# A change to a kernel

A Trainium2 kernel in Tile. Each change is traced through the code before it is run; then its result is given, and at the end why.

## The reference

~~~python
import jax, jax.numpy as jnp
from jax import lax
import numpy as np
D_MODEL = 1024
BATCH = 1
SEQ = 1024
DEPTH = 1
N_MEM = 256
D_MIX = D_MODEL
POOL_WIDTH = D_MIX // 2
POOL_WINDOWS = (2, 4, 8, 16)
POOL_GROUPS = len(POOL_WINDOWS)
POOL_GROUP_DIM = POOL_WIDTH // POOL_GROUPS
SGU_WIDTH = D_MIX - POOL_WIDTH
SGU_HEADS = 4
SGU_HEAD_DIM = SGU_WIDTH // SGU_HEADS
CHUNK = 128
D_IN_PROJ = POOL_WIDTH + 2 * SGU_WIDTH
XATTN_HEADS = 4
XATTN_HEAD_DIM = D_MODEL // XATTN_HEADS
D_FF = 2816
CONV_WIDTH = 3
EPS = 1e-6
kernel_name = "hybrid_pool_sgu_memxattn_convffn"
def rmsnorm(x, g):
    xf = x.astype(jnp.float32)
    y = xf * lax.rsqrt(jnp.mean(xf * xf, axis=-1, keepdims=True) + EPS)
    return (y * g.astype(jnp.float32)).astype(x.dtype)
def layernorm_nobias(x, g):
    xf = x.astype(jnp.float32)
    mu = jnp.mean(xf, axis=-1, keepdims=True)
    xc = xf - mu
    y = xc * lax.rsqrt(jnp.mean(xc * xc, axis=-1, keepdims=True) + EPS)
    return (y * g.astype(jnp.float32)).astype(x.dtype)
def pool_mixer(p, pool_w, pool_scale):
    B, S, _ = p.shape
    pf = p.astype(jnp.float32)
    c = jnp.pad(jnp.cumsum(pf, axis=1), ((0, 0), (1, 0), (0, 0)))
    t = jnp.arange(S)
    diffs = []
    for gi, win in enumerate(POOL_WINDOWS):
        sl = slice(gi * POOL_GROUP_DIM, (gi + 1) * POOL_GROUP_DIM)
        cg = c[..., sl]
        prev = jnp.pad(cg, ((0, 0), (win - 1, 0), (0, 0)))[:, :S]
        count = jnp.minimum(t + 1, win).astype(jnp.float32)[None, :, None]
        diffs.append((cg[:, 1:] - prev) / count - pf[..., sl])
    d = jnp.stack(diffs, axis=2).astype(p.dtype)
    y = jnp.einsum('bsgc,gcd->bsgd', d, pool_w).reshape(B, S, POOL_WIDTH)
    return y * pool_scale
def sgu_mixer(u, v, sgu_g, sgu_w, sgu_b):
    B, S, _ = u.shape
    vn = layernorm_nobias(v, sgu_g)
    vc = vn.reshape(B, S // CHUNK, CHUNK, SGU_HEADS, SGU_HEAD_DIM)
    mask = jnp.tril(jnp.ones((CHUNK, CHUNK), dtype=bool))
    w_masked = jnp.where(mask[None], sgu_w, jnp.zeros_like(sgu_w))
    z = jnp.einsum('hts,bnshd->bnthd', w_masked, vc) + sgu_b.T[:, :, None]
    return u * z.reshape(B, S, SGU_WIDTH)
def mem_cross_attention(xn, mem, mem_g, wq, wk, wv, wo):
    B, S, _ = xn.shape
    memn = rmsnorm(mem, mem_g)
    q = (xn @ wq).reshape(B, S, XATTN_HEADS, XATTN_HEAD_DIM)
    k = (memn @ wk).reshape(B, N_MEM, XATTN_HEADS, XATTN_HEAD_DIM)
    v = (memn @ wv).reshape(B, N_MEM, XATTN_HEADS, XATTN_HEAD_DIM)
    s = jnp.einsum('bshd,bmhd->bhsm', q, k).astype(jnp.float32) * (XATTN_HEAD_DIM ** -0.5)
    pr = jax.nn.softmax(s, axis=-1).astype(v.dtype)
    o = jnp.einsum('bhsm,bmhd->bshd', pr, v).reshape(B, S, D_MODEL)
    return o @ wo
def conv_ffn(xn, w_up, conv_w, conv_b, w_down):
    S = xn.shape[1]
    h = xn @ w_up
    hp = jnp.pad(h, ((0, 0), (CONV_WIDTH - 1, 0), (0, 0)))
    hc = conv_b + sum(conv_w[k] * hp[:, k:k + S] for k in range(CONV_WIDTH))
    gate, val = jnp.split(hc, 2, axis=-1)
    return (jax.nn.silu(gate) * val) @ w_down
def setup_inputs(seed: int = 0) -> dict:
    key = jax.random.key(seed)
    ks = jax.random.split(key, 24)
    f32 = jnp.float32
    n = lambda k, shape, s: (jax.random.normal(k, shape, f32) * s)
    gain = lambda k, shape: 1.0 + 0.05 * jax.random.normal(k, shape, f32)
    L = DEPTH
    return {
        "x": jax.random.normal(ks[0], (BATCH, SEQ, D_MODEL), f32),
        "mem": jax.random.normal(ks[1], (BATCH, N_MEM, D_MODEL), f32),
        "norm_mix_g": gain(ks[2], (L, D_MODEL)),
        "w_in": n(ks[3], (L, D_MODEL, D_IN_PROJ), D_MODEL ** -0.5),
        "pool_w": n(ks[4], (L, POOL_GROUPS, POOL_GROUP_DIM, POOL_GROUP_DIM), POOL_GROUP_DIM ** -0.5),
        "pool_scale": 1.0 + 0.1 * jax.random.normal(ks[5], (L, POOL_WIDTH), f32),
        "sgu_g": gain(ks[6], (L, SGU_WIDTH)),
        "sgu_w": n(ks[7], (L, SGU_HEADS, CHUNK, CHUNK), CHUNK ** -0.5),
        "sgu_b": 1.0 + 0.05 * jax.random.normal(ks[8], (L, SGU_HEADS, CHUNK), f32),
        "w_out": n(ks[9], (L, D_MIX, D_MODEL), D_MIX ** -0.5),
        "norm_xattn_g": gain(ks[10], (L, D_MODEL)),
        "mem_norm_g": gain(ks[11], (L, D_MODEL)),
        "wq": n(ks[12], (L, D_MODEL, D_MODEL), D_MODEL ** -0.5),
        "wk": n(ks[13], (L, D_MODEL, D_MODEL), D_MODEL ** -0.5),
        "wv": n(ks[14], (L, D_MODEL, D_MODEL), D_MODEL ** -0.5),
        "wo": n(ks[15], (L, D_MODEL, D_MODEL), D_MODEL ** -0.5),
        "norm_ffn_g": gain(ks[16], (L, D_MODEL)),
        "w_up": n(ks[17], (L, D_MODEL, 2 * D_FF), D_MODEL ** -0.5),
        "conv_w": n(ks[18], (L, CONV_WIDTH, 2 * D_FF), CONV_WIDTH ** -0.5),
        "conv_b": n(ks[19], (L, 2 * D_FF), 0.02),
        "w_down": n(ks[20], (L, D_FF, D_MODEL), D_FF ** -0.5),
        "final_norm_g": gain(ks[21], (D_MODEL,)),
    }
def reference(x, mem, norm_mix_g, w_in, pool_w, pool_scale, sgu_g, sgu_w, sgu_b, w_out,
              norm_xattn_g, mem_norm_g, wq, wk, wv, wo,
              norm_ffn_g, w_up, conv_w, conv_b, w_down, final_norm_g):
    h = x
    for l in range(DEPTH):
        xn = rmsnorm(h, norm_mix_g[l])
        proj = xn @ w_in[l]
        p = proj[..., :POOL_WIDTH]
        uv = jax.nn.gelu(proj[..., POOL_WIDTH:], approximate=False)
        u, v = uv[..., :SGU_WIDTH], uv[..., SGU_WIDTH:]
        y_pool = pool_mixer(p, pool_w[l], pool_scale[l])
        y_sgu = sgu_mixer(u, v, sgu_g[l], sgu_w[l], sgu_b[l])
        h = h + jnp.concatenate([y_pool, y_sgu], axis=-1) @ w_out[l]
        xn = rmsnorm(h, norm_xattn_g[l])
        h = h + mem_cross_attention(xn, mem, mem_norm_g[l], wq[l], wk[l], wv[l], wo[l])
        xn = rmsnorm(h, norm_ffn_g[l])
        h = h + conv_ffn(xn, w_up[l], conv_w[l], conv_b[l], w_down[l])
    return rmsnorm(h, final_norm_g)
_drawn_inputs = setup_inputs
def setup_inputs(seed=0):
    import zlib
    import numpy as np
    out = dict(_drawn_inputs(seed))
    spreads = {}
    factors = {'sgu_g': 4.086,
     'sgu_b': 3.144,
     'norm_xattn_g': 8.0,
     'mem_norm_g': 8.0,
     'conv_b': 27.457,
     'norm_ffn_g': 8.0}
    for name, (base, spread) in spreads.items():
        noise = np.random.default_rng([zlib.crc32(name.encode()), seed]).standard_normal(out[name].shape)
        drawn = base * np.exp(spread * noise) if base else spread * noise
        out[name] = __import__('jax').numpy.asarray(drawn.astype(out[name].dtype))
    for name, factor in factors.items():
        out[name] = (out[name] * factor).astype(out[name].dtype)
    return out
~~~

## The kernel

This version passes the check below. Lines that stand in the diff are not repeated here, as marked.

~~~python
from contextlib import ExitStack
import concourse.bass as bass
import concourse.tile as tile
from concourse import mybir
from concourse.masks import make_identity
from concourse._compat import with_exitstack
F32 = mybir.dt.float32
F32R = mybir.dt.float32r
AF = mybir.ActivationFunctionType
ALU = mybir.AluOpType
AX = mybir.AxisListType
ET = mybir.EngineType
P = 128
D = 1024
S = 1024
M = 256
NT = S // P
KT = D // P
DFF = 2816
NF = DFF // P
EPS = 1e-6
WINDOWS = (2, 4, 8, 16)
NPAR = 8 * 4 + 4 + 4 + 44 * 4
@with_exitstack
# ... lines 25 to 31 stand in the diff
    res = [pool.tile([P, D], F32, name=f"res{i}") for i in range(NT)]
    rawb = [pool.tile([P, 1024], F32, name=f"raw{i}") for i in range(2)]
    wb = [pool.tile([P, 1024], F32R, name=f"wb{i}") for i in range(4)]
    tb = [None] * 4
    ident = pool.tile([P, P], F32, name="ident")
    ones = pool.tile([P, P], F32, name="ones")
    par = pool.tile([P, NPAR], F32, name="par")
    small = pool.tile([P, 192], F32, name="small")
    keep = pool.tile([P, 32], F32, name="keep")
    mhalf = pool.tile([P, 1], F32, name="mhalf")
    inv = pool.tile([P, 16], F32, name="inv")
    def renew_half(i, h, dt):
        hslot[i, h] = pool.tile([P, 1024], dt, tag=f"h{i}_{h}", name=f"h{i}_{h}")
    def renew_temp(i, dt):
        tb[i] = pool.tile([P, 1024], dt, tag=f"tb{i}", name=f"tb{i}")
    def renew_misc(dt):
        return pool.tile([P, 1024], dt, tag="misc", name="misc")
    def half(i, h):
        if i < 12:
            return slot[i][:, h * 1024 : (h + 1) * 1024]
        return hslot[i, h]
    def quarter(s, k):
        return half(s, k % 4 // 2)[:, k % 2 * 512 : k % 2 * 512 + 512]
    for i in range(12, 16):
        for h in range(2):
            renew_half(i, h, F32)
    for i in range(4):
        renew_temp(i, F32)
    misc = renew_misc(F32R)
    def f32(ap):
        return ap.bitcast(F32)
    def big():
        return psum.tile([P, 1024], F32, tag="big", name="big")
    def sm():
        return psum.tile([P, 512], F32, tag="sm", name="sm", bufs=4)
    pg1, pgm, pg2, pg2s = (par[:, 8 * i : 8 * i + 8] for i in range(4))
    psg = par[:, 32:36]
    pps = par[:, 36:40]
    pconv = par[:, 40:216].rearrange("p (f c) -> p f c", c=4)
    nsmall = [0]
    def tiny(n=1):
        if nsmall[0] + n > 192:
            nsmall[0] = 0
        i = nsmall[0]
        nsmall[0] += n
        return small[:, i : i + n]
    raws = [list(rawb)]
    nraw = [0]
    def raw():
        r = raws[0][nraw[0] % len(raws[0])]
        nraw[0] += 1
        return r
    nw = [0]
    def wpair():
        i = nw[0] % 2
        nw[0] += 1
        return wb[2 * i], wb[2 * i + 1]
    nt = [0]
    trange = [[0, 1, 2, 3]]
    def temp():
# ... lines 92 to 103 stand in the diff
        if scale is None:
            nc.scalar.copy(hi, src)
            nc.vector.tensor_tensor(lo, src, f32(hi), ALU.subtract)
        else:
            nc.scalar.activation(hi, src, AF.Copy, scale=scale)
            nc.vector.scalar_tensor_tensor(lo, src, scale, f32(hi), ALU.mult, ALU.subtract)
    def load(dst, src):
        nc.sync.dma_start(dst, src)
    def rstd_row(src, r, junk=None):
        ss, v = tiny(), tiny()
        nc.scalar.activation(temp() if junk is None else junk, src, AF.Square, accum_out=ss)
# ... lines 115 to 131 stand in the diff
        return v(4 * t + k // 4), v(4 * t + 2 + k // 4)
    vw = lambda k: tuple(slot[s + k // 4].rearrange("p (k n) -> p k n", k=4)[:, k % 4] for s in (8, 10))
    raws[0] = [half(s, h) for s in (12, 13, 14, 15) for h in (0, 1)] + list(rawb)
    def xload(t, kp):
        r = raw().rearrange("p (k n) -> p k n", k=2)
        load(r, a["xT"][t, kp])
        return r
    def xsplit(t, kp, r):
        for j in range(2):
            k = 2 * kp + j
            hi, lo = xT(t, k)
            split(r[:, j], hi, lo, pg1[:, k : k + 1])
    def vsplit(kp, r):
        for j in range(2):
            hi, lo = vw(2 * kp + j)
            split(r[:, j], hi, lo)
    rx, rv = [], []
    for kp in range(4):
        rx.append(xload(0, kp))
        r = raw().rearrange("p (k n) -> p k n", k=2)
        load(r, a["w_v"][kp])
        rv.append(r)
    load(par[:, 24:NPAR], a["params"][:, 24:NPAR])
    for i in range(4):
        load(res[i], a["x"][i])
    rxb = [xload(1, 0), xload(1, 1)]
    for kp in range(4):
        xsplit(0, kp, rx[kp])
        vsplit(kp, rv[kp])
    rxb += [xload(1, 2), xload(1, 3)]
    for i in range(4, 8):
        load(res[i], a["x"][i])
    raws[0] = list(rawb)
    nraw[0] = 0
    vps = [sm() for _ in range(4)]
    for k in range(KT):
        wh, wl = vw(k)
        xh, xl = xT(0, k)
        for t in range(4):
            c = slice(t * P, (t + 1) * P)
            mm3(vps[t], xh[:, c], xl[:, c], wh, wl, k == 0, k == KT - 1)
    rstd1 = [rstd_row(res[i], keep[:, i : i + 1]) for i in range(4)]
    for kp in range(4):
        xsplit(1, kp, rxb[kp])
    rstd1 += [rstd_row(res[i], keep[:, i : i + 1]) for i in range(4, 8)]
    vn = [quarter(12 + i // 4, i) for i in range(8)]
    def v_norm(i, ps):
        nc.scalar.activation(vn[i], ps, AF.Gelu, scale=rstd1[i])
        st, mv, vr, rs = tiny(6), tiny(2), tiny(), tiny()
        nc.vector.bn_stats(st, vn[i])
        nc.vector.bn_aggr(mv, st)
        nc.vector.tensor_scalar(vr, mv[:, 1:2], EPS, None, ALU.add)
        nc.gpsimd.tensor_tensor(rs, vr, mhalf, ALU.pow)
        nc.vector.tensor_scalar(vn[i], vn[i], mv[:, 0:1], rs, ALU.subtract, ALU.mult)
    for i in range(4):
        v_norm(i, vps[i])
    sgw = half(14, 0)[:, 0:512].rearrange("p (h t) -> p h t", h=4)
    sgb = half(14, 0)[:, 512:1024]
    load(sgw, a["sgu_w"])
    load(sgb, a["sgu_b"].broadcast_to([P, 512]))
    nc.gpsimd.affine_select(
        out=sgw, in_=sgw, pattern=[[0, 4], [1, P]], compare_op=ALU.is_ge, fill=0.0, base=0, channel_multiplier=-1
    )
    for i in range(4, 8, 2):
        b = big()
        for j in range(2):
            c = slice((i + j - 4) * P, (i + j - 3) * P)
            for k in range(KT):
                xh, xl = xT(1, k)
# ... lines 201 to 216 stand in the diff
        s = 12 if c >= 2 else 14
        return half(s, c % 2), half(s + 1, c % 2)
    def in_proj(m):
        wh, wl = stream(a["w_pu"][m], 8)
        b = big()
        for t in range(2):
            for k in range(KT):
# ... lines 224 to 231 stand in the diff
        z = temp()
        for q in range(2):
            zp = sm()
            for j in range(4):
                c = 4 * q + j
                mm(zp[:, j * P : (j + 1) * P], vn[c][:, h * P : (h + 1) * P], sgw[:, h], True, True)
            nc.vector.scalar_tensor_tensor(
                z[:, q * 512 : (q + 1) * 512].rearrange("p (c t) -> p c t", c=4),
                zp.rearrange("p (c t) -> p c t", c=4),
                psg[:, h : h + 1],
                sgb[:, h * P : (h + 1) * P].rearrange("p (o t) -> p o t", o=1).broadcast_to([P, 4, P]),
                ALU.mult,
                ALU.add,
            )
        nc.vector.tensor_tensor(z, z, u, ALU.mult)
        split(z, *yT(4 + h))
    plw = misc.rearrange("p (s g d) -> p s g d", s=2, g=4)
    r = raw()
    load(r[:, :512], a["pool_w"])
    split(r[:, :512], misc[:, :512], misc[:, 512:])
    def window(g, b):
        win = WINDOWS[g]
        p = tb[1]
        nc.vector.tensor_tensor(p, b, R, ALU.mult)
        src, w, n = p, 1, 0
        bufs = yT(g)
        while w < win:
            dst = bufs[n % 2]
            nc.gpsimd.tensor_copy(dst[:, :w], src[:, :w])
            nc.vector.tensor_tensor(dst[:, w:], src[:, w:], src[:, : S - w], ALU.add)
            src, w, n = dst, 2 * w, n + 1
        e = win - 1
        nc.vector.tensor_tensor(src[:, :e], src[:, :e], inv[:, :e], ALU.mult)
        nc.vector.tensor_tensor(src[:, :e], src[:, :e], p[:, :e], ALU.subtract)
        nc.vector.scalar_tensor_tensor(src[:, e:], src[:, e:], 1.0 / win, p[:, e:], ALU.mult, ALU.subtract)
        split(src, tb[2], tb[3])
    def pool_out(g):
        s = 12 if g >= 2 else 14
        renew_half(s, g % 2, F32R)
        renew_half(s + 1, g % 2, F32R)
        b = big()
        for t in range(2):
            c = slice(t * 512, (t + 1) * 512)
            mm3(b[:, c], plw[:, 0, g], plw[:, 1, g], tb[2][:, c], tb[3][:, c], True, True)
        split(b, *yT(g), pps[:, g : g + 1])
    def wo_at(n, c):
        i = (c + 4) % 8
        v = lambda s: slot[s].rearrange("p (k n) -> p k n", k=4)[:, i % 4]
        return v(4 * n + i // 4), v(4 * n + 2 + i // 4)
    def wo_load(n, kp):
        r = raw()
        load(r.rearrange("p (k n) -> p k n", k=2), a["w_out"][n, kp])
        i = (2 * kp + 4) % 8
        split(r, half(4 * n + i // 4, (i % 4) // 2), half(4 * n + 2 + i // 4, (i % 4) // 2))
    renew_temp(2, F32R)
    renew_temp(3, F32R)
    pending = None
    for g in (3, 2, 1, 0):
        b = in_proj(4 + (3 - g))
        if g == 0:
            for kp in (2, 3, 0, 1):
                wo_load(0, kp)
        if pending is not None:
            pool_out(pending)
        window(g, b)
        pending = g
    def add_res(i, n, ps):
        r = res[i][:, n * 512 : (n + 1) * 512]
        nc.vector.tensor_tensor(r, r, ps, ALU.add)
    def mix_out(ps, n, i, cs, start, stop):
        c_ = slice(i * P, (i + 1) * P)
        for c in cs:
            yh, yl = yT(c)
            wh, wl = wo_at(n, c)
            mm3(ps, yh[:, c_], yl[:, c_], wh, wl, start and c == cs[0], stop and c == cs[-1])
    sgu_c, pool_c = (4, 5, 6, 7), (3, 2, 1, 0)
    first = [sm() for _ in range(4)]
    for i in range(4):
        mix_out(first[i], 0, i, sgu_c, True, False)
    pool_out(0)
    renew_temp(2, F32)
    renew_temp(3, F32)
    misc = renew_misc(F32)
    trange[0] = [0, 1, 2, 3]
    for i in range(4):
        mix_out(first[i], 0, i, pool_c, False, True)
        add_res(i, 0, first[i])
    for kp in (2, 3, 0, 1):
        wo_load(1, kp)
    for i in range(4, 8):
        ps = sm()
        mix_out(ps, 0, i, sgu_c + pool_c, True, True)
        add_res(i, 0, ps)
    memT = [slot[s].rearrange("p (k m) -> p k m", k=8) for s in (0, 1)]
    kT = [slot[s].rearrange("p (k m) -> p k m", k=8) for s in (2, 3)]
    vT = [slot[s].rearrange("p (k m) -> p k m", k=8) for s in (4, 5)]
    Rm = misc[:, :256]
    def mem_prepare():
        for q in range(2):
            r = raw().rearrange("p (k m) -> p k m", k=4)
            load(r, a["memT"][:, 4 * q : 4 * q + 4])
# ... lines 333 to 345 stand in the diff
    rstd2 = []
    for i in range(8):
        ps = sm()
# ... lines 349 to 358 stand in the diff
            for j in range(2):
                wh, wl = stream(w[2 * q + j], 8)
                for k in range(KT):
                    mm3(b[:, j * M : (j + 1) * M], wh[:, k], wl[:, k], memT[0][:, k], memT[1][:, k], k == 0, k == KT - 1)
            t = temp()[:, :512]
            nc.vector.tensor_tensor(
                t.rearrange("p (j m) -> p j m", j=2),
                b.rearrange("p (j m) -> p j m", j=2),
                Rm.rearrange("p (o m) -> p o m", o=1).broadcast_to([P, 2, M]),
                ALU.mult,
            )
            t = t.rearrange("p (j m) -> p j m", j=2)
# ... lines 371 to 387 stand in the diff
        for q in range(2):
            b = sm()
            for j in range(4):
                k = 4 * q + j
                transpose(b[:, j * P : (j + 1) * P], src[:, k * P : (k + 1) * P])
            b = b.rearrange("p (k t) -> p k t", k=4)
            split(b, hi[:, 4 * q : 4 * q + 4], lo[:, 4 * q : 4 * q + 4])
    x2 = {}
    def x2_turn(i):
        t = temp()
        nc.vector.tensor_scalar(t, res[i], rstd2[i], None, ALU.mult)
# ... lines 399 to 404 stand in the diff
        xh, xl = x2.pop(i)
        for n in range(2):
            c = slice(n * 512, (n + 1) * 512)
            for k in range(KT):
                ah, al = Aw(k)
                mm3(b[:, c], xh[:, k], xl[:, k], ah[:, c], al[:, c], k == 0, k == KT - 1)
        nm, sums, rc = tiny(4), tiny(4), tiny(4)
        nc.vector.tensor_reduce(nm, b.rearrange("p (h m) -> p h m", h=4), AX.X, ALU.max, negate=True)
        p = temp()
        for h in range(4):
            c = slice(h * M, (h + 1) * M)
            nc.scalar.activation(p[:, c], b[:, c], AF.Exp, bias=nm[:, h : h + 1], accum_out=sums[:, h : h + 1])
        nc.vector.reciprocal(rc, sums)
        p3 = p.rearrange("p (h m) -> p h m", h=4)
        nc.vector.tensor_tensor(
            p3, p3, rc.rearrange("p (h o) -> p h o", o=1).broadcast_to([P, 4, M]), ALU.mult
        )
# ... lines 422 to 428 stand in the diff
        if i + 2 < 8:
            x2_turn(i + 2)
        if 1 <= i < 7:
            p_turn(i - 1)
    def B_at(n, hm):
        if n == 0:
            s = (10, 11) if hm < 4 else (12, 13)
        else:
# ... lines 437 to 443 stand in the diff
            for j in range(2):
                mm3(b, vT[0][:, 2 * h + j, c], vT[1][:, 2 * h + j, c], wh[:, j], wl[:, j], j == 0, j == 1)
            split(b, *B_at(n, 2 * h + mt))
    B_head(0, 0)
    p_turn(6)
    B_head(0, 1)
    B_head(0, 2)
    p_turn(7)
    B_head(0, 3)
    def attn_out(n, i):
        b = sm()
        ph, pl = PT(i)
        for hm in range(8):
            bh, bl = B_at(n, hm)
            mm3(b, ph[:, hm], pl[:, hm], bh, bl, hm == 0, hm == 7)
        add_res(i, n, b)
    for i in range(8):
        if i == 7:
            B_head(1, 0)
            B_head(1, 1)
# ... lines 464 to 476 stand in the diff
        r = rstd_row(res[i], keep[:, i : i + 1], t)
        nc.vector.scalar_tensor_tensor(t, res[i], r, g3, ALU.mult, ALU.mult)
        xs[i] = t
    def x3_turn(i):
        src = xs.pop(i)
        c = slice((i % 4) * P, (i % 4 + 1) * P)
        for q in range(2):
            b = sm()
            for j in range(4):
# ... lines 486 to 575 stand in the diff
    col = lambda v: np.asarray(v).reshape(-1, P).T
    w_in, conv_w, conv_b = (np.asarray(v)[0] for v in (w_in, conv_w, conv_b))
    x, mem = np.asarray(x)[0], np.asarray(mem)[0]
    cols = lambda w: w.reshape(8, P, -1, P).transpose(2, 1, 0, 3)
    w_p = cols(w_in[:, :512])
    conv = np.stack([conv_w[0], conv_w[1], conv_w[2], conv_b], axis=-1)
    g2 = col(norm_xattn_g[0])
    return {
        "params": np.concatenate(
            [col(norm_mix_g[0]), col(mem_norm_g[0]), g2, g2, col(sgu_g[0]), col(pool_scale[0]),
             conv.reshape(44, P, 4).transpose(1, 0, 2).reshape(P, 176)], axis=1),
        "x": x.reshape(8, P, D),
        "xT": x.T.reshape(4, 2, P, 2, 512).transpose(3, 0, 2, 1, 4),
        "w_v": w_in[:, 1024:].reshape(4, 2, P, 512).transpose(0, 2, 1, 3),
        "w_pu": np.concatenate([cols(w_in[:, 512:1024]), w_p[::-1]], axis=0),
        "pool_w": np.asarray(pool_w)[0].transpose(1, 0, 2).reshape(P, 512),
        "sgu_w": np.asarray(sgu_w)[0].transpose(2, 0, 1),
        "sgu_b": np.asarray(sgu_b)[0].reshape(1, 512),
        "w_out": np.asarray(w_out)[0].reshape(4, 2, P, 2, 512).transpose(3, 0, 2, 1, 4),
        "memT": mem.T.reshape(8, P, M).transpose(1, 0, 2),
        "mem": mem.reshape(2, P, D),
        "wk": cols(np.asarray(wk)[0]),
        "wv": cols(np.asarray(wv)[0]),
        "wqT": cols(np.asarray(wq)[0].T),
        "wo": np.asarray(wo)[0].reshape(4, 2, P, 2, 512).transpose(3, 0, 2, 1, 4),
        "g3": np.asarray(norm_ffn_g)[0].reshape(1, D),
        "w_up": cols(np.asarray(w_up)[0]),
        "w_down": np.asarray(w_down)[0].reshape(NF, P, D),
        "gF": np.asarray(final_norm_g).reshape(1, D),
    }
def kernel(**inputs):
    import numpy as _np
    import concourse.bacc as _bacc
    import concourse.tile as _tile
    from concourse.bass_utils import run_bass_kernel_spmd as _run
    nc = _bacc.Bacc("TRN2", target_bir_lowering=False, num_devices=1)
    arrays, aps = {}, {}
    for name, v in _layout(**inputs).items():
        v = _np.ascontiguousarray(v)
        arrays[f"in_{name}_dram"] = v
        aps[name] = nc.dram_tensor(f"in_{name}_dram", v.shape, mybir.dt.from_np(v.dtype), kind="ExternalInput").ap()
    out = nc.dram_tensor("out_0_dram", (S, D), F32, kind="ExternalOutput").ap()
    with _tile.TileContext(nc) as tc:
        kernel_body(tc, aps, out)
    r = _run(nc, [arrays], core_ids=[0])
    return r.results[0]["out_0_dram"].reshape(1, S, D)
~~~

## The check

Each version is built for the chip and then run in the instruction-level simulator with its race detector on. The run must end, and the outputs must be finite and agree with the reference within bounds. A version can fail by a data race, a semaphore race, a deadlock, NaN or inf, wrong values, a read of memory that it has not written, or a refusal by the build. The simulator fills memory that was never written with NaN and refuses most reads of bytes that still belong to an earlier tile. Tile gives a tile its slot at its first write; tiles of one tag take their slots in the order in which the code first writes them, while other ready work may be reordered; a deadlock over slots is found when the kernel is built.

## Change 1, to the kernel above

~~~diff
--- before.py
+++ after.py
@@ -25,7 +25,10 @@
 def kernel_body(ctx: ExitStack, tc: tile.TileContext, a, out: bass.AP):
     nc = tc.nc
     pool = ctx.enter_context(tc.tile_pool(name="sb", bufs=1))
-    psum = ctx.enter_context(tc.tile_pool(name="ps", bufs=2, space=bass.MemoryType.PSUM))
+    ps_attn = ExitStack()
+    psum = ps_attn.enter_context(
+        tc.tile_pool(name="ps", bufs=2, space=bass.MemoryType.PSUM, reuse_waits="tile")
+    )
     ctx.enter_context(tc.manual_schedule(engines={ET.PE, ET.SP}))
     slot = [pool.tile([P, 2048], F32R, name=f"slot{i}") for i in range(12)]
     hslot = {}
@@ -92,12 +95,12 @@
         t = tb[trange[0][nt[0] % len(trange[0])]]
         nt[0] += 1
         return t
-    def mm(o, l, r, start, stop):
-        i = nc.tensor.matmul(o, l, r, start=start, stop=stop)
-    def mm3(o, lh, ll, rh, rl, start, stop):
-        mm(o, lh, rh, start, False)
-        mm(o, lh, rl, False, False)
-        mm(o, ll, rh, False, stop)
+    def mm(o, l, r, start, stop, more=False):
+        i = nc.tensor.matmul(o, l, r, start=start, stop=stop, skip_group_check=more)
+    def mm3(o, lh, ll, rh, rl, start, stop, more=False):
+        mm(o, lh, rh, start, False, more)
+        mm(o, lh, rl, False, False, more)
+        mm(o, ll, rh, False, stop, more)
     def transpose(o, i_):
         i = nc.tensor.transpose(o, i_, ident)
     def split(src, hi, lo, scale=None):
@@ -115,17 +118,24 @@
         nc.vector.tensor_scalar(v, ss, 1.0 / D, EPS, ALU.mult, ALU.add)
         nc.gpsimd.tensor_tensor(r, v, mhalf, ALU.pow)
         return r
-    def stream(src_ap, k):
+    def stream(src_ap, k, parts=1):
         r = raw()
         load(r.rearrange("p (k n) -> p k n", k=k), src_ap)
         hi, lo = wpair()
-        split(r, hi, lo)
+        with tc.high_priority():
+            for q in range(parts):
+                c = slice(q * 1024 // parts, (q + 1) * 1024 // parts)
+                split(r[:, c], hi[:, c], lo[:, c])
         return (hi.rearrange("p (k n) -> p k n", k=k), lo.rearrange("p (k n) -> p k n", k=k))
     nc.vector.memset(mhalf, -0.5)
     for i in range(15):
         nc.gpsimd.memset(inv[:, i : i + 1], 1.0 / (i + 1))
     nc.gpsimd.memset(ones, 1.0)
     make_identity(nc, ident)
+    warm = sm()
+    for _ in range(8):
+        mm(warm[:, :P], ones, ones, True, True)
+    nc.scalar.copy(tb[0][:, :1], ones[:, :1])
     load(par[:, 0:24], a["params"][:, 0:24])
     def xT(t, k):
         v = lambda s: slot[s].rearrange("p (k n) -> p k n", k=4)[:, k % 4]
@@ -201,16 +211,6 @@
                 mm3(b[:, j * 512 : (j + 1) * 512], xh[:, c], xl[:, c], *vw(k), k == 0, k == KT - 1)
         for j in range(2):
             v_norm(i + j, b[:, j * 512 : (j + 1) * 512])
-    R = tb[0]
-    trange[0] = [1, 2, 3]
-    for h in range(2):
-        b = sm()
-        for j in range(4):
-            i = 4 * h + j
-            d = temp()[:, :P]
-            nc.vector.tensor_scalar(d, ident, rstd1[i], None, ALU.mult)
-            mm(b[:, j * P : (j + 1) * P], ones, d, True, True)
-        nc.vector.tensor_copy(R[:, h * 512 : (h + 1) * 512], b)
     def yT(c):
         if c >= 4:
             return half(8 + (c - 4) // 2, c % 2), half(10 + (c - 4) // 2, c % 2)
@@ -224,8 +224,19 @@
                 xh, xl = xT(t, k)
                 mm3(b[:, t * 512 : (t + 1) * 512], wh[:, k], wl[:, k], xh, xl, k == 0, k == KT - 1)
         return b
+    trange[0] = [1, 2, 3]
     for h in range(4):
         b = in_proj(h)
+        if h == 0:
+            R, dg = tb[0], temp()
+            for q in range(2):
+                rp = sm()
+                for j in range(4):
+                    i = 4 * q + j
+                    d = dg[:, i * P : (i + 1) * P]
+                    nc.vector.tensor_scalar(d, ident, rstd1[i], None, ALU.mult)
+                    mm(rp[:, j * P : (j + 1) * P], ones, d, True, True)
+                nc.vector.tensor_copy(R[:, q * 512 : (q + 1) * 512], rp)
         u = temp()
         nc.vector.tensor_tensor(u, b, R, ALU.mult)
         nc.scalar.activation(u, u, AF.Gelu)
@@ -333,13 +344,15 @@
             for j in range(4):
                 k = 4 * q + j
                 split(r[:, j], memT[0][:, k], memT[1][:, k], pgm[:, k : k + 1])
-        b = sm()
         for q in range(2):
             r = raw()
             load(r, a["mem"][q])
-            rs = rstd_row(r, keep[:, 8 + q : 9 + q])
+            rstd_row(r, keep[:, 8 + q : 9 + q])
+    def mem_row():
+        b = sm()
+        for q in range(2):
             d = temp()[:, :P]
-            nc.vector.tensor_scalar(d, ident, rs, None, ALU.mult)
+            nc.vector.tensor_scalar(d, ident, keep[:, 8 + q : 9 + q], None, ALU.mult)
             mm(b[:, q * P : (q + 1) * P], ones, d, True, True)
         nc.vector.tensor_copy(Rm, b[:, :256])
     nc.vector.tensor_scalar(pg2s, pg2, 1.0 / 16, None, ALU.mult)
@@ -349,10 +362,13 @@
         mix_out(ps, 1, i, sgu_c + pool_c, True, True)
         add_res(i, 1, ps)
         rstd2.append(rstd_row(res[i], keep[:, 16 + i : 17 + i]))
+        if i == 1:
+            mem_prepare()
         if i == 6:
-            mem_prepare()
-    raws[0] = list(rawb)
+            mem_row()
+    raws[0] = rawb + [tb[2], tb[3]]
     nraw[0] = 0
+    trange[0] = [0, 1]
     def mem_proj(w, dst):
         for q in range(4):
             b = sm()
@@ -371,17 +387,6 @@
             split(t, dst[0][:, 2 * q : 2 * q + 2], dst[1][:, 2 * q : 2 * q + 2])
     mem_proj(a["wk"], kT)
     mem_proj(a["wv"], vT)
-    Aw = lambda dt: (half(8 + dt // 2, dt % 2), half(12 + dt // 2, dt % 2))
-    for dt in range(KT):
-        wh, wl = stream(a["wqT"][dt], 8)
-        b = big()
-        for h in range(4):
-            for j in range(2):
-                k = 2 * h + j
-                mm3(b[:, h * M : (h + 1) * M], wh[:, k], wl[:, k], kT[0][:, k], kT[1][:, k], j == 0, j == 1)
-        split(b, *Aw(dt), pg2s[:, dt : dt + 1])
-    raws[0] = list(rawb)
-    nraw[0] = 0
     pt_slots = ((6, 7), (0, 1), (2, 3), (8, 9))
     PT = lambda i: tuple(half(s, i % 2).rearrange("p (k t) -> p k t", k=8) for s in pt_slots[i // 2])
     def turn(src, hi, lo):
@@ -399,6 +404,22 @@
         hi, lo = wpair()
         x2[i] = tuple(w.rearrange("p (k t) -> p k t", k=8) for w in (hi, lo))
         turn(t, *x2[i])
+    def streams_done():
+        x2_turn(0)
+        raws[0] = list(rawb)
+        nraw[0] = 0
+        trange[0] = [0, 1, 2, 3]
+    Aw = lambda dt: (half(8 + dt // 2, dt % 2), half(12 + dt // 2, dt % 2))
+    for dt in range(KT):
+        if dt == KT - 1:
+            streams_done()
+        wh, wl = stream(a["wqT"][dt], 8)
+        b = big()
+        for h in range(4):
+            for j in range(2):
+                k = 2 * h + j
+                mm3(b[:, h * M : (h + 1) * M], wh[:, k], wl[:, k], kT[0][:, k], kT[1][:, k], j == 0, j == 1)
+        split(b, *Aw(dt), pg2s[:, dt : dt + 1])
     pr = {}
     def scores(i):
         b = big()
@@ -422,7 +443,6 @@
         pr[i] = p
     def p_turn(i):
         turn(pr.pop(i), *PT(i))
-    x2_turn(0)
     x2_turn(1)
     for i in range(8):
         scores(i)
@@ -437,7 +457,7 @@
             s = (14, 15) if hm < 4 else (12, 13)
         return tuple(quarter(x, hm) for x in s)
     def B_head(n, h):
-        wh, wl = stream(a["wo"][n, h], 2)
+        wh, wl = stream(a["wo"][n, h], 2, 2)
         for mt in range(2):
             b = sm()
             c = slice(mt * P, (mt + 1) * P)
@@ -464,13 +484,15 @@
         attn_out(0, i)
     B_head(1, 2)
     B_head(1, 3)
-    x3_slots = (((4, 5), (10, 11)), ((6, 7), (0, 1)))
-    def x3(t, k):
+    blk = {"B11": (4, 10), "B21": (5, 11), "B12": (0, 1), "B22": (6, 7),
+           "T1": (2, 3), "T2": (8, 9), "T3": (12, 13), "T4": (14, 1)}
+    def xb(name, k):
         return tuple(
-            slot[x3_slots[t][s][k // 4]].rearrange("p (k n) -> p k n", k=4)[:, k % 4] for s in range(2)
+            quarter(s, k) if s >= 12 else slot[s].rearrange("p (k n) -> p k n", k=4)[:, k] for s in blk[name]
         )
     g3 = misc
     load(g3, a["g3"].broadcast_to([P, D]))
+    trange[0] = [0, 1, 2]
     xs = {}
     def norm3(i):
         t = temp()
@@ -486,90 +508,296 @@
                 k = 4 * q + j
                 transpose(b[:, j * P : (j + 1) * P], src[:, k * P : (k + 1) * P])
             hi, lo = (
-                slot[x3_slots[i // 4][s][q]].rearrange("p (k n) -> p k n", k=4)[:, :, c] for s in range(2)
+                slot[s].rearrange("p (k n) -> p k n", k=4)[:, :, c] for s in blk[f"B{q + 1}{i // 4 + 1}"]
             )
             split(b.rearrange("p (k t) -> p k t", k=4), hi, lo)
     for i in range(8):
         attn_out(1, i)
-        norm3(i)
         if i >= 2:
             x3_turn(i - 2)
-    def up(b, w, t):
-        for k in range(KT):
-            xh, xl = x3(t, k)
-            mm3(b[:, t * 512 : (t + 1) * 512], w[0][:, k], w[1][:, k], xh, xl, k == 0, k == KT - 1)
-    def conv(b, f):
-        c = lambda j: pconv[:, f, j : j + 1]
-        t = temp()
-        nc.scalar.activation(t, b, AF.Identity, bias=c(3), scale=c(2))
-        nc.vector.scalar_tensor_tensor(t[:, 1:], b[:, : S - 1], c(1), t[:, 1:], ALU.mult, ALU.add)
-        nc.vector.scalar_tensor_tensor(t[:, 2:], b[:, : S - 2], c(0), t[:, 2:], ALU.mult, ALU.add)
-        return t
-    act = lambda f: tuple(half(s + 2 * (f // 2 % 2), f % 2) for s in (12, 13))
-    wd_slots = ((2, 3), (8, 9))
-    wd = lambda f: tuple(half(s, f % 2) for s in wd_slots[f // 2 % 2])
-    def glu(gb, vb, f):
-        tg = conv(gb, f)
-        nc.scalar.activation(tg, tg, AF.Silu)
-        tv = conv(vb, NF + f)
-        nc.vector.tensor_tensor(tg, tg, tv, ALU.mult)
-        split(tg, *act(f))
-    def wd_load(f):
-        r = raw()
-        load(r, a["w_down"][f])
-        split(r, *wd(f))
-    def down(i, n, fs):
-        b = sm()
-        down_part(b, i, n, fs, True, True)
-        add_res(i, n, b)
-    def down_part(b, i, n, fs, start, stop):
-        c, cn = slice(i * P, (i + 1) * P), slice(n * 512, (n + 1) * 512)
-        for f in fs:
-            ah, al = act(f)
-            wh, wl = wd(f)
-            mm3(b, ah[:, c], al[:, c], wh[:, cn], wl[:, cn], start and f == fs[0], stop and f == fs[-1])
-    gF = misc
-    for f in range(NF):
-        wg = stream(a["w_up"][f], 8)
-        wv_ = stream(a["w_up"][NF + f], 8)
-        gb, vb = big(), big()
-        if f == 0:
-            up(gb, wg, 0)
-            x3_turn(6)
-            up(vb, wv_, 0)
-            x3_turn(7)
-            up(gb, wg, 1)
-            up(vb, wv_, 1)
-            load(gF, a["gF"].broadcast_to([P, D]))
+        norm3(i)
+    NC = NF // 2
+    ring = [rawb[0][:, :512], rawb[0][:, 512:], rawb[1][:, :512], rawb[1][:, 512:], misc[:, :512]]
+    rA11, rA21, rA22, rA12, rS1 = ring
+    wd_raw = misc[:, 512:]
+    ps_attn.close()
+    psum = ctx.enter_context(
+        tc.tile_pool(name="ps2", bufs=4, space=bass.MemoryType.PSUM, reuse_waits="tile")
+    )
+    bank = [psum.tile([P, 512], F32, tag=f"bank{q}", name=f"bank{q}", bufs=1) for q in range(4)]
+    sg = [[tb[f][:, t * 512 : (t + 1) * 512] for t in range(2)] for f in range(2)]
+    tvs = [tb[2][:, t * 512 : (t + 1) * 512] for t in range(2)]
+    ntv = [0]
+    def hl(t):
+        return t[:, :512], t[:, 512:]
+    def blk4(ap):
+        return ap.rearrange("p (k f) -> p k f", k=4)
+    def load_pair(kind, c):
+        f0, f1 = (kind * NF + 2 * c + j for j in range(2))
+        load(blk4(rA11), a["w_up"][f0, :, 0:4])
+        load(blk4(rA21), a["w_up"][f1, :, 0:4])
+        load(blk4(rA22), a["w_up"][f1, :, 4:8])
+        load(blk4(rA12), a["w_up"][f0, :, 4:8])
+    def product(o, w, name, start=True, stop=True, more=False):
+        wh, wl = (blk4(x) for x in hl(w))
+        for k in range(4):
+            xh, xl = xb(name, k)
+            mm3(o, wh[:, k], wl[:, k], xh, xl, start and k == 0, stop and k == 3, more)
+    edge = {}
+    def conv(src, f, t, kind, j):
+        c = lambda q: pconv[:, f, q : q + 1]
+        o = tvs[ntv[0] % 2]
+        ntv[0] += 1
+        stt = nc.vector.scalar_tensor_tensor
+        nc.scalar.activation(o, src, AF.Identity, bias=c(3), scale=c(2))
+        stt(o[:, 1:], src[:, :511], c(1), o[:, 1:], ALU.mult, ALU.add)
+        stt(o[:, 2:], src[:, :510], c(0), o[:, 2:], ALU.mult, ALU.add)
+        if t == 0:
+            edge[kind, j] = tiny(2)
+            nc.vector.tensor_copy(edge[kind, j], src[:, 510:512])
         else:
-            up(gb, wg, 0)
-            up(gb, wg, 1)
-            up(vb, wv_, 0)
-            up(vb, wv_, 1)
-        wd_load(f)
-        glu(gb, vb, f)
-        if f % 2 == 1 and 3 <= f < NF - 1:
-            for i in range(8):
-                for n in range(2):
-                    down(i, n, (f - 3, f - 2))
-    def final(i):
-        o = temp()
-        r = rstd_row(res[i], keep[:, 16 + i : 17 + i], o)
-        nc.vector.scalar_tensor_tensor(o, res[i], r, gF, ALU.mult, ALU.mult)
-        nc.sync.dma_start(out[i * P : (i + 1) * P, :], o)
-    last = (NF - 4, NF - 3, NF - 2, NF - 1)
-    bs = [sm() for _ in range(4)]
-    for j in range(4):
-        down_part(bs[j], j // 2, j % 2, last[:2], True, False)
-    for j in range(4):
-        down_part(bs[j], j // 2, j % 2, last[2:], False, True)
-        add_res(j // 2, j % 2, bs[j])
-        if j % 2:
-            final(j // 2)
-    for i in range(2, 8):
+            e = edge.pop((kind, j))
+            stt(o[:, 0:2], e, c(0), o[:, 0:2], ALU.mult, ALU.add)
+            stt(o[:, 0:1], e[:, 1:2], c(1), o[:, 0:1], ALU.mult, ALU.add)
+        if kind == 0:
+            nc.scalar.activation(sg[j][t], o, AF.Silu)
+        else:
+            nc.vector.tensor_tensor(sg[j][t], sg[j][t], o, ALU.mult)
+    def act_at(c, j, t, lo_tiles=None):
+        q = 2 * j + t
+        if c == NC - 1:
+            return (slot[4][:, q * 512 : (q + 1) * 512], slot[10][:, q * 512 : (q + 1) * 512])
+        return slot[0][:, q * 512 : (q + 1) * 512], half(15, j)[:, t * 512 : (t + 1) * 512]
+    def act_split(c, j, t):
+        split(sg[j][t], *act_at(c, j, t))
+    wdp = {}
+    nwd = [0]
+    def wd_load(c, q):
+        load(wd_raw, a["w_down"][2 * c + q % 2, :, q // 2 * 512 : (q // 2 + 1) * 512])
+    def wd_split(c, q):
+        if c == NC - 1:
+            wdp[c, q] = tuple(slot[s][:, q * 512 : (q + 1) * 512] for s in (5, 11))
+        else:
+            wdp[c, q] = hl((wb[2], wb[3], tb[3])[nwd[0] % 3])
+            nwd[0] += 1
+        split(wd_raw, *wdp[c, q])
+    todo = []
+    ready = {}
+    nprep = [0]
+    def prepare():
+        if nprep[0] >= len(todo):
+            return
+        kind, c, q = todo[nprep[0]]
+        w = wb[nprep[0] % 2]
+        ready[kind, c, q] = w
+        nprep[0] += 1
+        sub = lambda o, x, y: nc.vector.tensor_tensor(o, x, y, ALU.subtract)
+        with tc.high_priority():
+            if q == 0:
+                load_pair(kind, c)
+            split((rA11, rA12, rA11, rA21, rS1, rA22, rA12)[q], *hl(w))
+            if q == 0:
+                nc.vector.tensor_tensor(rS1, rA21, rA22, ALU.add)
+                sub(rA21, rA11, rA21)
+                sub(rA11, rS1, rA11)
+            if q == 1:
+                sub(rA12, rA12, rA11)
+    def pair(kind, c, X, Z, Y, V, between=None):
+        f0, f1 = (kind * NF + 2 * c + j for j in range(2))
+        name = "G" if kind == 0 else "V"
+        if kind == 0:
+            c11, c21, c22 = sg[0][0], sg[1][0], sg[1][1]
+        else:
+            renew_half(15, 0, F32)
+            renew_half(15, 1, F32)
+            c11, c21, c22 = half(15, 0)[:, :512], half(15, 1)[:, :512], half(15, 1)[:, 512:]
+        add = lambda o, x: nc.vector.tensor_tensor(o, o, x, ALU.add)
+        def go(q, o, xname, start=True, stop=True):
+            product(o, ready.pop((kind, c, q)), xname, start, stop, not start)
+            prepare()
+        def finish(j, t):
+            if kind == 1:
+                act_split(c, j, t)
+        go(0, X, "B11", True, True)
+        nc.scalar.copy(c11, X)
+        go(1, Z, "B21")
+        add(c11, Z)
+        conv(c11, f0, 0, kind, 0)
+        if kind == 1:
+            renew_half(15, 0, F32R)
+        finish(0, 0)
+        go(2, X, "T2", False)
+        nc.scalar.copy(c21, X)
+        go(3, Y, "T3")
+        go(4, X, "T1", False)
+        nc.scalar.copy(c22, X)
+        add(c22, Y)
+        add(c21, Y)
+        go(5, V, "T4")
+        add(c21, V)
+        conv(c21, f1, 0, kind, 1)
+        conv(c22, f1, 1, kind, 1)
+        if kind == 1:
+            renew_half(15, 1, F32R)
+        finish(1, 0)
+        finish(1, 1)
+        go(6, X, "B22", False)
+        conv(X, f0, 1, kind, 0)
+        finish(0, 1)
+    def down_part(b, c, i, q, start, stop):
+        j, cols = q % 2, slice(i % 4 * P, (i % 4 + 1) * P)
+        ah, al = act_at(c, j, i // 4)
+        wh, wl = wdp[c, q]
+        mm3(b, ah[:, cols], al[:, cols], wh, wl, start, stop)
+    def add_high(i, n, b):
+        with tc.high_priority():
+            add_res(i, n, b)
+    def down(c):
+        bs = {}
+        def part(i, n, j):
+            if j == 0:
+                bs[i] = sm()
+            down_part(bs[i], c, i, 2 * n + j, j == 0, j == 1)
+            if j == 1:
+                add_high(i, n, bs.pop(i))
+        for i in range(6):
+            part(i, 0, 0)
+            part(i, 0, 1)
+        part(6, 0, 0)
+        part(7, 0, 0)
+        with tc.high_priority():
+            wd_split(c, 3)
+        part(6, 0, 1)
+        part(7, 0, 1)
+        part(0, 1, 0)
+        part(1, 1, 0)
+        part(0, 1, 1)
+        part(1, 1, 1)
+        for i in range(2, 8):
+            part(i, 1, 0)
+            part(i, 1, 1)
+    for c in range(NC):
+        for kind in range(2):
+            if c:
+                todo += [(kind, c, q) for q in range(7)]
+    tt = nc.vector.tensor_tensor
+    def combine(h):
+        c = slice(h * 256, (h + 1) * 256)
+        for k in range(4):
+            (b11h, b11l), (b12h, b12l), (b22h, b22l) = (
+                tuple(f32(x)[:, c] for x in xb(n, k)) for n in ("B11", "B12", "B22")
+            )
+            u, t1, t2, t3 = (tb[3][:, q * 256 : (q + 1) * 256] for q in range(4))
+            tt(u, b12h, b12l, ALU.add)
+            tt(t1, u, b11h, ALU.subtract)
+            tt(t1, t1, b11l, ALU.subtract)
+            tt(t2, b22h, t1, ALU.subtract)
+            tt(t2, t2, b22l, ALU.add)
+            split(t2, *(x[:, c] for x in xb("T2", k)))
+            tt(t3, b22h, u, ALU.subtract)
+            tt(t3, t3, b22l, ALU.add)
+            split(t3, *(x[:, c] for x in xb("T3", k)))
+            split(t1, *(x[:, c] for x in xb("T1", k)))
+    wA11, wA12, wA21, wA22 = wb
+    def plain(o, t, wa, wc):
+        product(o, wa, f"B1{t + 1}", True, False)
+        product(o, wc, f"B2{t + 1}", False)
+    def load_plain(kind):
+        load_pair(kind, 0)
+        for r, w in ((rA11, wA11), (rA12, wA12), (rA21, wA21), (rA22, wA22)):
+            split(r, *hl(w))
+    load_plain(0)
+    plain(bank[0], 0, wA11, wA12)
+    combine(0)
+    with tc.high_priority():
+        x3_turn(6)
+        x3_turn(7)
+    plain(bank[1], 0, wA21, wA22)
+    plain(bank[2], 1, wA11, wA12)
+    plain(bank[3], 1, wA21, wA22)
+    with tc.high_priority():
+        load_plain(1)
+    val = [sm() for _ in range(4)]
+    plain(val[2], 1, wA11, wA12)
+    plain(val[3], 1, wA21, wA22)
+    plain(val[0], 0, wA11, wA12)
+    plain(val[1], 0, wA21, wA22)
+    prepare()
+    prepare()
+    combine(1)
+    for b, f, t in ((0, 0, 0), (2, 0, 1), (1, 1, 0), (3, 1, 1)):
+        conv(bank[b], f, t, 0, f)
+    conv(val[0], NF, 0, 1, 0)
+    act_split(0, 0, 0)
+    conv(val[1], NF + 1, 0, 1, 1)
+    act_split(0, 1, 0)
+    for k in range(4):
+        (b21h, b21l), (t2h, t2l) = (tuple(f32(x) for x in xb(n, k)) for n in ("B21", "T2"))
+        t4 = tb[3][:, k % 2 * 512 : k % 2 * 512 + 512]
+        nc.gpsimd.tensor_tensor(t4, b21h, t2h, ALU.subtract)
+        nc.gpsimd.tensor_tensor(t4, t4, t2l, ALU.subtract)
+        nc.gpsimd.tensor_tensor(t4, t4, b21l, ALU.add)
+        split(t4, *xb("T4", k))
+    renew_temp(3, F32R)
+    for f in range(2):
+        conv(val[2 + f], NF + f, 1, 1, f)
+        act_split(0, f, 1)
+    rot = 0
+    for c in range(NC):
+        if c:
+            pair(0, c, *(bank[(rot + q) % 4] for q in range(4)))
+            rot += 1
+            down(c - 1)
+        for q in range(3 if c < NC - 1 else 0):
+            wd_load(c, q)
+            wd_split(c, q)
+        if c < NC - 1:
+            wd_load(c, 3)
+        if c:
+            with tc.high_priority() if c == NC - 1 else ExitStack():
+                pair(1, c, *(bank[(rot + q) % 4] for q in range(4)))
+            rot += 1
+    for q in range(4):
+        wd_load(NC - 1, q)
+        wd_split(NC - 1, q)
+    gF = rawb[0]
+    load(gF, a["gF"].broadcast_to([P, D]))
+    outs = [tb[0], tb[1], tb[2], rawb[1]]
+    sums = {}
+    def final(i, n):
+        c = slice(n * 512, (n + 1) * 512)
+        o, ss = outs[i % 4], tiny()
+        nc.scalar.activation(o[:, c], res[i][:, c], AF.Square, accum_out=ss)
+        if n == 0:
+            sums[i] = tiny()
+            nc.vector.tensor_scalar(sums[i], ss, D * EPS, None, ALU.add)
+            return
+        v, r = tiny(), tiny()
+        nc.vector.tensor_scalar(v, ss, sums.pop(i), 1.0 / D, ALU.add, ALU.mult)
+        nc.gpsimd.tensor_tensor(r, v, mhalf, ALU.pow)
+        for q in range(2):
+            c = slice(q * 512, (q + 1) * 512)
+            nc.vector.scalar_tensor_tensor(o[:, c], res[i][:, c], r, gF[:, c], ALU.mult, ALU.mult)
+            nc.sync.dma_start(out[i * P : (i + 1) * P, c], o[:, c])
+    c = NC - 1
+    bs = [sm() for _ in range(4)] + [bank[(rot + q) % 4] for q in range(4)]
+    for q in range(7):
+        down_part(bs[q], c, q // 2, 2 * (q % 2), True, False)
+    for i in range(8):
         for n in range(2):
-            down(i, n, last)
-        final(i)
+            if i < 4:
+                b = bs[2 * i + n]
+            else:
+                b = sm()
+            if i > 3 or (i, n) == (3, 1):
+                down_part(b, c, i, 2 * n, True, False)
+            down_part(b, c, i, 2 * n + 1, False, True)
+            add_high(i, n, b)
+            if i < 4:
+                final(i, n)
+            else:
+                with tc.high_priority():
+                    final(i, n)
 def _layout(x, mem, norm_mix_g, w_in, pool_w, pool_scale, sgu_g, sgu_w, sgu_b, w_out, norm_xattn_g, mem_norm_g,
             wq, wk, wv, wo, norm_ffn_g, w_up, conv_w, conv_b, w_down, final_norm_g):
     import numpy as np
~~~

### Trace

1. Hunks in order.
 - Pools: the PSUM pool moves into `ps_attn` with `reuse_waits="tile"`.
 - `mm`/`mm3`: `more` is passed as `skip_group_check`.
 - `stream`: the split runs at high priority, in `parts` pieces.
 - Warm-up: 8 matmuls on an `sm` tile, plus a one-column copy to `tb[0]`.
 - R: its construction moves inside `h == 0`.
 - Memory: `mem_prepare` runs at i == 1, and the new `mem_row` at i == 6.
 - Streams: `raws` gains `tb[2]`, `tb[3]`, and `trange` becomes [0, 1].
 - Query fold: the `wqT` loop moves below `x2_turn`. `streams_done()` runs at dt == 7, and `x2_turn(0)` moves into it.
 - `B_head` splits in two parts.
 - FFN: rewritten with blocks B/T, seven products per pair, `bank[0..3]`, `sm` tiles from pool `ps2`, new conv edges, down projection and final norm.

2. PSUM space. The old pool holds `big` at 2 x 4 KiB and `sm` at 4 x 2 KiB, which is 16 KiB. The new pool has four `bank` tags at 2 KiB with bufs=1, and `sm` with bufs=4, again 16 KiB. `ps_attn.close()` comes before `ps2` is opened. `sm()` reads the rebound name `psum`, so `x3_turn(6)` and `x3_turn(7)` allocate from `ps2`. Space closes.

3. Warm-up. `nc.gpsimd.memset(ones, 1.0)` writes all of `ones` before `mm(warm[:, :P], ones, ones, True, True)`. Nothing reads `warm`. Closed by the memset.

4. R. Is a temp reused too soon? `dg = temp()` takes one of tb 1..3, and its eight slices of 128 fill the 1024 columns. `u` and `z` take the other two. The two `rp` tiles are copied into halves of `tb[0]`, which `trange` [1, 2, 3] excludes. R precedes its first reader, `nc.vector.tensor_tensor(u, b, R, ALU.mult)`. Closed.

5. `mem_prepare` at i == 1. It writes slots 0 and 1. `wo_at(0, c)` used slots 0..3 in the n = 0 loops, already traced, and the n = 1 loop reads slots 4..7. `keep[:, 8:10]` is written there and read in `mem_row`; rstd2 uses `keep[:, 16:24]`. `Rm` is filled at i == 6, before `mem_proj`. Closed.

6. Streams now also load into `tb[2]` and `tb[3]`. They are F32 since `renew_temp(2, F32)` and `renew_temp(3, F32)`. `mem_proj` takes temps from tb 0 and 1 only. No overlap.

7. The `wpair` rotation around `streams_done`. `wpair` is unchanged: `i = nw[0] % 2`, then `nw[0] += 1`, returning `wb[2 * i], wb[2 * i + 1]`. There are only two pairs. Call the counter n on entry to dt == 7.
 - `streams_done()` calls `x2_turn(0)`, whose `hi, lo = wpair()` takes pair n % 2. `x2[0]` is made of views of that pair.
 - `stream(a["wqT"][7], 8)` then takes pair (n + 1) % 2.
 - After the loop, `x2_turn(1)` takes pair (n + 2) % 2, which equals n % 2.
 
 Question: does `scores(0)` read `x2[0]` before `x2_turn(1)` overwrites it? The printed order is `x2_turn(1)`, then `for i in range(8): scores(i)`. So `x2_turn(1)` comes first, and `x2[0]` and `x2[1]` are views of the same two `wb` tiles.

8. Could the parity be rescued? Concretely, if `x2_turn(0)` takes wb[0], wb[1], then `wqT[7]` takes wb[2], wb[3] and `x2_turn(1)` takes wb[0], wb[1] again. `stream` has exactly one `wpair()` whatever `parts` is. Before the change `x2_turn(0)` and `x2_turn(1)` were adjacent, so they took different pairs. The absolute value of n does not matter. These tiles are not renewed, so both views belong to live tiles: the second write is an ordered overwrite, and the read afterwards is of written bytes. No race and no stale tile arises. `xh, xl = x2.pop(0)` delivers the transposed rows of token tile 1.

9. Later trips. After `scores(0)`, `x2_turn(2)` takes the other pair (n + 3). `scores(1)` reads the first pair, which correctly holds tile 1. `x2_turn(3)` takes n + 4, after `scores(1)`. Trips 1 through 7 are correct. Only tokens 0..127 get the scores of tokens 128..255.

10. Does the error matter? The softmax rows for tile 0 are those of unrelated tokens. `norm_xattn_g` and `mem_norm_g` are scaled by 8, so score spreads are large and the distributions sharp, and the attention values are large beside the residual. `attn_out(n, 0)` adds them to `res[0]`. The convolution also carries rows 126 and 127 into tokens 128 and 129. That is 128 rows of finite, grossly different output. The later norms do not remove a wrong direction.

11. FFN algebra. `prepare` gives A11, A12, S2 = A21 + A22 - A11, S3 = A11 - A21, S1 = A21 + A22, A22, and S4 = A12 - S2. `combine` gives T1 = B12 - B11, T2 = B22 - T1, T3 = B22 - B12, and the GpSimd loop gives T4 = B21 - T2. Then c11 = A11·B11 + A12·B21, c21 = U2 + S3·T3 + A22·T4, c22 = U2 + S1·T1 + S3·T3, and X ends as U2 + S1·T1 + S4·B22, with U2 = A11·B11 + S2·T2. These are the four correct blocks.

12. Accumulation after reads. X gets `start=True` in product 0 only; products 2, 4 and 6 add to it with `skip_group_check`. The Trainium skill's PSUM page says a matmul without the first flag adds where the written bit is set, and that Vector and Scalar accesses leave the bits alone. No other group uses that bank in between. Closed.

13. FFN buffers. Product q's `wb[nprep % 2]` is refilled with q + 2 only after q is issued. The next pair's load follows product 5, when q = 6 has already been split from `rA12`. T4's low part reuses slot 1 after the last B12 product and after `combine(1)`. The fourth `wd` split reuses q = 0's buffer after all eight token tiles have read it. Edges carry h[510], h[511] and give tokens 512 and 513 the right taps. In the last chunk `act_at` uses slots 4 and 10 after product 0 has read B11, and the weights go to slots 5 and 11 after product 1 has read B21. Nothing fails here.

14. Weighing. Steps 7 to 9 give a fault that holds on every schedule, since it is the order written in the code. It involves written, live, finite data, so neither the race detector nor the memory checks should object. No build obstacle or slot cycle appeared in the printed lines; the accepted keywords of the builder remain a small uncertainty. Forecast: the run ends, and the output is wrong, first in token tile 0 of the attention.

Verdict before the run: it gives wrong values (chance of passing: 4 in 100).

### Result

The version gave wrong values.

~~~text
output 0 (1, 1024, 1024): relative error 4.942e-01 (under 2e-2 is asked for); farthest at (0, 36, 679): -3.6021621227264404 for 2.7186832427978516
~~~

## Trying a fix

Step 7 names the fault: `x2[0]` and `x2[1]` share one `wpair` result because `wqT[7]` streams between their turns. The message's (0, 36, 679), -3.602 for 2.719, lies at token 36, inside the token tile 0 that step 9 predicts wrong; 4.942e-01 is the overall error.

~~~diff
--- before.py
+++ after.py
@@ -412,7 +412,7 @@
     Aw = lambda dt: (half(8 + dt // 2, dt % 2), half(12 + dt // 2, dt % 2))
     for dt in range(KT):
+        wh, wl = stream(a["wqT"][dt], 8)
         if dt == KT - 1:
             streams_done()
-        wh, wl = stream(a["wqT"][dt], 8)
         b = big()
         for h in range(4):
~~~

The last stream now takes pair n % 2, `x2_turn(0)` the other, and `x2_turn(1)` the first again after the last fold matmuls in code order. The fold's last load uses raw index 23 % 4 = 3, thus `tb[3]`, while `x2_turn(0)` takes a temp from tb 0 or 1. PSUM space is unchanged. The remaining risk is a hidden fault in the rewritten FFN, whose algebra and buffers the trace recounted. Chance of passing: 90 in 100.

The patched version passed the check.

The run confirms that with the turn after the last `stream` the whole kernel agrees with the reference; the patched version was not run on a chip. The patch cures the fault. It gives up placing the turn of tile 0 before the split of the last `wqT` block, but keeps it ahead of that block's products. Calling `streams_done()` after the loop would also separate the pairs, but gives up that place too.

## Why change 1 failed

The deciding rule comes from the code: `wpair()` has two pairs, so a pair still to be read survives exactly one further take. The first reader, `scores(0)`, came after two further takes. In the earlier passing kernel `x2_turn(0)` and `x2_turn(1)` were adjacent, with no `stream` between them. A chip would compute the same wrong rows, since the order is in the program itself.

The trace in hindsight. Step 7 decided it by counting the takes n, n + 1 and n + 2 against the order `x2_turn(1)`, then `scores(i)`. Steps 8 and 9 hold as well. Step 14 left the builder's handling of `reuse_waits` and `skip_group_check` open; the failing version ran to a comparison, so the build accepts both. The patched version leaves the FFN as the change wrote it, and its pass bears out, for the simulator on the checked inputs, the conclusions of steps 11 to 13.

To carry over. When a call that takes from a rotating set of fixed buffers is moved ahead of another taker, count every take up to the last read of the moved result. With two pairs, one extra take in between makes the next turn overwrite it silently.
